# A change to a kernel

A Trainium2 kernel in raw Bass. Each change is traced through the code before it is run; then its result is given, and at the end why.

## The inputs

From the reference program:

~~~python
D_MODEL = 1024
BATCH = 1
SEQ = 512
DEPTH = 2
DEC_BATCH = 8
DEC_SEQ = 8
PAST_LEN = 256
PAGE_SIZE = 128
EPS = 1e-6
DN_HEADS = 4
DN_HEAD_DIM = 128
DN_WIDTH = DN_HEADS * DN_HEAD_DIM
CONV_WIDTH = 4
DN_CHUNK = 64
SWA_GROUPS = ((128, 1), (512, 4), (2048, 16))
N_SWA_GROUPS = len(SWA_GROUPS)
SWA_HEADS = 4
SWA_HEAD_DIM = 64
SWA_WIDTH = N_SWA_GROUPS * SWA_HEADS * SWA_HEAD_DIM
SWA_OUT = SWA_HEADS * SWA_HEAD_DIM
SWA_BLOCK = 128
ROPE_THETA = 10000.0
POOL_WINDOWS = (2, 4, 8, 16)
N_POOL_GROUPS = len(POOL_WINDOWS)
POOL_GROUP = 384
POOL_WIDTH = N_POOL_GROUPS * POOL_GROUP
POOL_BUF = max(POOL_WINDOWS) - 1
N_BRANCH = 3
IN_SIZES = (3 * DN_WIDTH, DN_WIDTH, DN_HEADS, DN_HEADS, 3 * SWA_WIDTH, POOL_WIDTH, N_BRANCH * D_MODEL)
IN_COLS = sum(IN_SIZES)
PEER_KEYS = 128
PEER_EXPERTS = PEER_KEYS * PEER_KEYS
PEER_HEADS = 8
PEER_TOPK = 16
PEER_DKEY = 256
PEER_BLOCK = 128
kernel_name = "hybrid_deltanet_dilated_pool_peer_step"
~~~

The reference program's inputs, by name, type and shape:

~~~text
x_prompt: float32 [1, 512, 1024]
x_sample: float32 [8, 8, 1024]
state_delta: float32 [2, 8, 4, 128, 128]
state_conv: float32 [2, 8, 3, 1536]
cache_win0: float32 [2, 8, 128, 2, 4, 64]
cache_win1: float32 [2, 8, 256, 2, 4, 64]
cache_win2: float32 [2, 8, 256, 2, 4, 64]
state_pool: float32 [2, 8, 15, 1536]
norm_mix: float32 [2, 1024]
w_in: float32 [2, 1024, 8968]
conv_w: float32 [2, 4, 1536]
a_log: float32 [2, 4]
dt_bias: float32 [2, 4]
dn_norm: float32 [2, 128]
w_pool: float32 [2, 4, 384, 384]
pool_scale: float32 [2, 1536]
w_branch: float32 [2, 2304, 1024]
w_out: float32 [2, 1024, 1024]
norm_ffn: float32 [2, 1024]
peer_query: float32 [2, 1024, 2048]
peer_subkeys: float32 [2, 2, 128, 128]
peer_up: float32 [2, 16384, 1024]
peer_down: float32 [2, 16384, 1024]
norm_final: float32 [1024]
~~~

## The kernel

This version passes the check below. Parts that the changes do not touch are left out, as marked.

~~~python
import math
import numpy as np
from contextlib import ExitStack
import concourse.bass as bass
from concourse import mybir
F32 = mybir.dt.float32
U32 = mybir.dt.uint32
ALU = mybir.AluOpType
ACT = mybir.ActivationFunctionType
AX = mybir.AxisListType
D = 1024
DEPTH = 2
SEQ, NB, NT = 512, 8, 8
PAST = 256
EPS = 1e-6
H, HD = 4, 128
QKV = 3 * H * HD
# ... lines 18 to 23 left out
PW = len(POOLS) * PG
PBUF = max(POOLS) - 1
# ... lines 26 to 32 left out
P = 128
TILES = 5
KT = D // P
NS = NB * NT
TOK = SEQ + NS
HALF = TOK // 2
ROWS = [P, P, P, P, NS]
LEVELS = 7
_names = {}
def fresh(name):
    _names[name] = _names.get(name, 0) + 1
    return f"{name}_{_names[name]}"
def cols(n):
    return slice(n * P, n * P + ROWS[n])
_at = 0
CONST = {}
# ... lines 49 to 55 stand in the diff
NEG = -1.0e30
def constants():
    c = np.zeros((P, N_CONST), np.float32)
    def put(name, a):
        o, n = CONST[name]
        c[: a.shape[0], o:o + n] = a.reshape(a.shape[0], -1)
    i = np.arange(P)
    same = (i[:, None] // NT == i[None, :] // NT) & (i[:, None] < NS) & (i[None, :] < NS)
    le = i[:, None] <= i[None, :]
    put("ident", np.eye(P))
    put("upper_p", le * 1.0)
    put("upper_s", (le & same) * 1.0)
    put("cap_p", np.where(le, 0.0, NEG))
    put("cap_s", np.where(le & same, 0.0, NEG))
    put("full_s", same * 1.0)
    lv = [((i[None, :] >> j) % 2 == 1) & ((i[:, None] >> j) == (i[None, :] >> j) - 1) for j in range(LEVELS)]
    put("levels", np.stack(lv, 1) * 1.0)
# ... lines 73 to 77 left out
    put("amask", np.where(np.concatenate(seg, 1), 0.0, NEG))
    t, quad = i[:, None] % NT, i[:, None] // 32
    seg = [np.arange(128)[None] >= t]
    for _, dil in GROUPS[1:]:
        seg.append((PAST + t - np.arange(PAST)[None]) % dil == 0)
    k = np.arange(32)[None]
    for _, dil in GROUPS:
        seg.append((quad == k // NT) & (k % NT <= t) & ((t - k % NT) % dil == 0))
    put("smask", np.where(np.concatenate(seg, 1), 0.0, NEG))
    inv = np.float32(10000.0) ** (-np.arange(32, dtype=np.float32) / np.float32(32))
    pos = np.concatenate([np.arange(SEQ), PAST + np.arange(NS) % NT, np.zeros(TILES * P - TOK)])
    ang = pos.astype(np.float32).reshape(TILES, P).T[:, :, None] * inv.astype(np.float32)
    put("cos", np.cos(ang))
    put("sin", np.sin(ang))
    cnt = [1.0 / np.minimum(float(w), np.arange(16) + 1.0) for w in POOLS]
# ... lines 93 to 98 stand in the diff
    def __init__(self, make, keep):
        self.loaded = make("loaded")
        self.loaded2 = make("loaded2")
        self.loaded3 = make("loaded3")
        self.map0 = make("map0")
        self.map1 = make("map1")
# ... lines 105 to 111 left out
        self.pe_a = make("pe_a")
        self.pe_b = make("pe_b")
# ... lines 114 to 117 left out
        self.act_b = make("act_b")
# ... lines 119 to 126 left out
        self.pool_a = make("pool_a")
# ... lines 128 to 154 left out
        self.u_copied = make("u_copied")
# ... lines 156 to 172 left out
        self.st_scaled = make("st_scaled")
# ... lines 174 to 185 left out
AT_MIX, AT_LATE, AT_WORK = 0, 8192, 16384
# ... lines 187 to 189 left out
        self.nc, self.at, self.end = nc, at, end
    def __call__(self, name, shape, dt=F32):
        at = self.at
# ... lines 193 to 204 left out
def bc(ap, dim, n):
    v = ap.unsqueeze(dim)
    shape = list(v.shape)
    shape[dim] = n
    return v.broadcast_to(shape)
def table(g, name, rows=P):
    o, n = CONST[name]
    return g.consts[0:rows, o:o + n]
def ident(g, rows=P):
    return table(g, "ident", rows)[:, 0:rows]
def layer(ap, l):
    names = " ".join(f"d{i}" for i in range(len(ap.shape) - 1))
    first = names.split(" ")[0]
    return ap[bass.ds(l, 1)].rearrange(f"a {names} -> (a {first}) {names[len(first) + 1:]}")
def clear_semaphores(nc, g):
    with nc.Block() as block:
        @block.gpsimd
        def _(pool):
            for first, last in g.runs:
                pool.sem_clear(range(first, last + 1))
def norm_stage(nc, g, gamma, rows, sb, transposed=True, sources=()):
    s = g.s
    gam, junk, ss = sb("gam", [P, D]), sb("junk", [P, D]), sb("ss", [P, 8])
    if True:
        with nc.Block() as block:
            @block.sync
            def _(sp):
                sp.dma_start(gam[:], gamma.broadcast_to([P, D])).then_inc(s.loaded, 16)
# ... lines 233 to 237 left out
            def _(act):
# ... lines 239 to 248 left out
                nc.scalar.activation(ss[:, 0:TILES], ss[:, 0:TILES], ACT.Sqrt).then_inc(s.act_b, 1)
                if transposed:
                    for u in range(2 * TILES):
                        n, half = u // 2, u % 2
                        act.wait_ge(s.pe_a, u + 1)
# ... lines 254 to 257 left out
            def _(dve):
# ... lines 259 to 263 left out
                dve.wait_ge(s.act_b, 1)
# ... lines 265 to 269 left out
            if transposed:
                @block.tensor
                def _(pe):
                    for u in range(2 * TILES):
                        n, half = u // 2, u % 2
# ... lines 275 to 281 left out
                        last.then_inc(s.pe_a, 1)
# ... lines 283 to 291 left out
        last = nc.tensor.matmul(part_b(g, u), weights(k), rhs(k)[:, HALF:TOK], start=k == 0, stop=k == nk - 1)
# ... lines 293 to 319 left out
def delta_stage(nc, g, t, o, l):
    w_in = layer(t["w_in"], l)
    sb = g.space(AT_LATE)
    zT, cc = sb("zT", [P, 4, TOK]), sb("cc", [P, 12, TOK])
# ... lines 324 to 328 left out
    first = inner.above()
# ... lines 330 to 335 left out
def delta_in(nc, g, t, o, l, w_in, zT, cc, vecs, ab, heads, ring, slabs, sb):
# ... lines 337 to 339 left out
    vrows, old, new = sb("vrows", [61, P]), sb("old", [24, QKV]), sb("new", [27, QKV])
# ... lines 341 to 343 left out
    with nc.Block() as block:
        @block.sync
        def _(sp):
            load_slabs(sp, g, ring, slabs, ahead=2)
            sp.wait_ge(s.act_d, 1)
            sp.dma_start(layer(o["conv_p"], l).rearrange("b j c -> (b j) c"), new[0:3]).then_inc(s.stored, 16)
            sp.dma_start(layer(o["conv_s"], l).rearrange("b j c -> (b j) c"), new[3:27]).then_inc(s.stored, 16)
# ... lines 351 to 353 left out
        def _(pe):
            for u in range(16):
# ... lines 356 to 360 left out
                if u % 4 == 3:
                    pe.wait_ge(s.pe_a, u + 1)
                    pe.sem_inc(s.slab_free, 1)
                if u == 0:
# ... lines 365 to 368 left out
                    last.then_inc(s.pe_b, 1)
# ... lines 370 to 377 left out
                if 0 <= c < NORMED:
# ... lines 379 to 381 left out
                    else:
                        pe.wait_ge(s.act_b, 2)
                    nc.tensor.matmul(g.ps[:, 7, :], ones[:], sq[:, c % 4, 0:SEQ], start=True, stop=True)
                    nc.tensor.matmul(g.ps[:, 5, 0:NS], ones[:], sq[:, c % 4, SEQ:TOK], start=True, stop=True).then_inc(s.pe_e, 1)
# ... lines 386 to 397 left out
        def _(act):
# ... lines 399 to 403 left out
            act.dma_start(heads[:, 0:4], t["a_log"][bass.ds(l, 1)].broadcast_to([P, 4])).then_inc(s.loaded3, 16)
            act.dma_start(heads[:, 4:8], t["dt_bias"][bass.ds(l, 1)].broadcast_to([P, 4])).then_inc(s.loaded3, 16)
            for u in range(16):
                act.wait_ge(s.pe_a, u + 1)
                if u < 12:
                    nc.scalar.copy(ext[:, u, CONV - 1:CONV - 1 + HALF], part_a(g, u)).then_inc(s.act_a, 1)
                else:
                    nc.scalar.activation(zT[:, u - 12, 0:HALF], part_a(g, u), ACT.Silu).then_inc(s.act_a, 1)
                    act.wait_ge(s.dve_a, 2 * (u + 1))
                    nc.scalar.activation(zT[:, u - 12, HALF:TOK], zT[:, u - 12, HALF:TOK], ACT.Silu).then_inc(s.link_act, 1)
                if u == 0:
                    act.wait_ge(s.pe_b, 1)
                    nc.scalar.copy(vecs[:, 0:61], g.ps[:, 5, 0:61]).then_inc(s.act_b, 1)
                    nc.scalar.copy(samples[:, :, :, 0:CONV - 1],
                                   g.ps[:, 5, 64:352].rearrange("p (c b j) -> p c b j", c=12, b=NB)).then_inc(s.act_b, 1)
                c = u - 1
                if 0 <= c < 12:
                    act.wait_ge(s.dve_c, c + 1)
                    nc.scalar.activation(cc[:, c, :], cc[:, c, :], ACT.Silu).then_inc(s.act_c, 1)
                if 0 <= c < NORMED:
# ... lines 424 to 426 left out
                    nc.scalar.activation(sq[:, c % 4, :], cc[:, c, :], ACT.Square).then_inc(s.act_e, 1)
# ... lines 428 to 430 left out
                if u == 14:
                    act.wait_ge(s.pe_d, 1)
                    nc.scalar.copy(new[:].rearrange("p (j c) -> p j c", j=3), g.ps[0:27, 5:8, :]).then_inc(s.act_d, 1)
        @block.vector
        def _(dve):
            link = Link(dve, s.link_dve)
            def convolve(c):
                dve.wait_ge(s.act_a, c + 1)
                dve.wait_ge(s.act_b, 2)
# ... lines 440 to 457 left out
            for u in range(16):
                dve.wait_ge(s.pe_a, u + 1)
# ... lines 460 to 462 left out
                else:
                    nc.vector.tensor_copy(zT[:, u - 12, HALF:TOK], part_b(g, u)).then_inc(s.dve_a, 2)
# ... lines 465 to 469 left out
                if 0 <= c < NORMED:
                    dve.wait_ge(s.pe_e, c + 1)
                    link(nc.vector.tensor_scalar(rn[:, c, 0:SEQ], g.ps[:, 7, :], EPS, None, ALU.add))
                    nc.vector.tensor_scalar(rn[:, c, SEQ:TOK], g.ps[:, 5, 0:NS], EPS, None, ALU.add).then_inc(s.dve_d, 1)
# ... lines 474 to 487 left out
def heads_of(a, n):
    r = ROWS[n]
    return a[0:r, n * 512:n * 512 + H * r].rearrange("p (h c) -> p h c", h=H)
SQ = 4 * 512 + H * NS
def delta_chunks(nc, g, t, o, l, zT, cc, vecs, ab, heads, gb, sb):
    s = g.s
    krow, vrow = sb("krow", [P, TILES, 512]), sb("vrow", [P, TILES, 512])
    dec, low, lowm, inv, invT, mid = (sb(n, [P, SQ]) for n in ("dec", "low", "lowm", "inv", "invT", "mid"))
    kbg = sb("kbg", [P, TILES, 512])
    st = sb("st", [P, H, NB, HD])
# ... lines 498 to 504 left out
    row = lambda a, n: a[0:ROWS[n], n, :].rearrange("p (h d) -> p h d", h=H)
    bank = lambda b, r, w: g.ps[0:r, b, 0:H * w].rearrange("p (h c) -> p h c", h=H)
# ... lines 507 to 523 left out
    with nc.Block() as block:
        @block.tensor
        def _(pe):
# ... lines 527 to 546 left out
            def mix(n, j):
# ... lines 548 to 555 left out
                last.then_inc(s.pe_a, 1)
            def update(n, j):
# ... lines 558 to 576 left out
                if j > 0:
# ... lines 578 to 582 left out
                    last.then_inc(s.pe_b, 1)
# ... lines 584 to 607 left out
        def _(act):
# ... lines 609 to 612 left out
            nc.scalar.activation(gb[:, :, 4:8], ab[:, :, 4:8], ACT.Exp, scale=-1.0).then_inc(s.act_b, 1)
            nc.scalar.activation(ab[:, :, 0:4], ab[:, :, 0:4], ACT.Ln, bias=1.0).then_inc(s.act_b, 1)
            for u in range(2 * TILES):
                n, v = u // 2, u % 2
                act.wait_ge(s.pe_e, u + 1)
                nc.scalar.copy((vrow if v else krow)[0:ROWS[n], n, :], g.ps[0:ROWS[n], u % 2, :]).then_inc(s.act_e, 1)
            for k, step in enumerate(steps):
                if k < TILES:
                    n, r = k, ROWS[k]
                    act.wait_ge(s.dve_d, n + 1)
                    nc.scalar.activation(heads_of(dec, n), heads_of(dec, n), ACT.Exp).then_inc(s.act_d, 1)
# ... lines 624 to 626 left out
                    nc.scalar.activation(egr[:, (n % 2) * 512:(n % 2) * 512 + H * r].rearrange("p (h c) -> p h c", h=H),
                                         bank(2, P, r), ACT.Exp).then_inc(s.act_c, 1)
                for n, j in step:
                    if j:
                        act.wait_ge(s.pe_a, mixed((n, j)))
                        if j > 1:
                            act.wait_ge(s.pe_b, mixed((n, j - 1)))
                        nc.scalar.copy(heads_of(mid, n), bank(mid_bank((n, j)), ROWS[n], ROWS[n])).then_inc(s.act_a, 1)
        @block.vector
        def _(dve):
# ... lines 637 to 643 left out
            dve.wait_ge(s.act_b, 2)
# ... lines 645 to 658 left out
            def products(n):
# ... lines 660 to 662 left out
                link(nc.vector.tensor_tensor(heads_of(low, n), heads_of(dec, n), bank(3, r, r), ALU.mult))
                link(nc.vector.tensor_tensor(heads_of(low, n), heads_of(low, n), bank(5, r, r), ALU.mult))
                nc.vector.tensor_tensor(heads_of(dec, n), heads_of(dec, n), bank(6, r, r), ALU.mult).then_inc(s.banks_read, 1)
# ... lines 666 to 670 left out
                else:
                    ins = nc.vector.tensor_copy(lastg[:, 16:48].rearrange("p (h b) -> p h b", h=H),
                                                e.rearrange("p h (b j) -> p h b j", j=NT)[:, :, :, NT - 1])
                link(ins)
                nc.vector.tensor_tensor(cc[:, 0:H, cols(n)], cc[:, 0:H, cols(n)], e, ALU.mult).then_inc(s.dve_c, 1)
            def update(n, j):
                r = ROWS[n]
                if j < LEVELS - 1:
# ... lines 679 to 681 left out
                    nc.vector.tensor_tensor(heads_of(inv, n), bc(ident(g, r), 1, H) if j == 0 else heads_of(inv, n),
                                            bank(inv_bank((n, j)), r, r), ALU.subtract).then_inc(s.inv_done, 1)
                if j > 0:
                    dve.wait_ge(s.pe_b, mixed((n, j)))
                    nc.vector.tensor_tensor(heads_of(invT, n), heads_of(invT, n), bank(invT_bank((n, j)), r, r), ALU.subtract
# ... lines 687 to 694 left out
        def _(pool):
            heads2 = lambda ap: ap.rearrange("b t v h d -> b t v (h d)")
            for i in range(3):
                src, dst = heads2(layer(t[f"cache_win{i}"], l)), heads2(layer(o[f"win{i}_s"], l))
                keep = min(GROUPS[i][0], PAST + NT)
                drop = src.shape[1] + NT - keep
                pool.dma_start(dst[:, 0:keep - NT], src[:, drop:]).then_inc(s.stored2, 16)
            def scale_rows(n):
# ... lines 703 to 705 left out
                nc.gpsimd.tensor_tensor(row(kbg, n), row(krow, n), bc(cl[0:r, n, 8:12], 2, HD), ALU.mult).then_inc(s.pool_a, 1)
                pool.wait_ge(s.pool_a, 2 * n + 1)
                nc.gpsimd.tensor_tensor(row(krow, n), row(krow, n), bc(cl[0:r, n, 4:8], 2, HD), ALU.mult).then_inc(s.pool_b, 1)
                nc.gpsimd.tensor_tensor(row(vrow, n), row(vrow, n), bc(gb[0:r, n, 4:8], 2, HD), ALU.mult).then_inc(s.pool_a, 1)
            for k, step in enumerate(steps):
                for n, j in step:
# ... lines 712 to 716 left out
                    else:
                        pool.wait_ge(s.pe_a, mixed((n, j - 1)))
                    nc.gpsimd.tensor_tensor(heads_of(lowm, n), heads_of(low, n), bc(level(n, j), 1, H), ALU.mult).then_inc(s.masked, 1)
                    if j == 0:
                        pool.wait_ge(s.masked, made((n, 0)))
                        nc.gpsimd.tensor_tensor(heads_of(invT, n), bc(ident(g, ROWS[n]), 1, H), heads_of(lowm, n), ALU.subtract
                                                ).then_inc(s.started, 1)
                if 0 <= k - 3 < TILES:
                    scale_rows(k - 3)
# ... lines 726 to 735 stand in the diff
    mean = cl[:].rearrange("p n c -> p (n c)")[:, 0:16].rearrange("p (n h) -> p n h", n=4)
    sd_out = layer(o["delta_s"], l)
    z_of = lambda n: zT[:, :, cols(n)]
    out_bank = lambda n: (3, 1)[n % 2]
    with nc.Block() as block:
        @block.sync
        def _(sp):
            for h in range(H):
                sp.dma_start(st[:, h], layer(t["state_delta"], l)[:, h].rearrange("b d e -> d b e")).then_inc(s.loaded, 16)
            sp.wait_ge(s.dve_b, 4)
            sp.dma_start(layer(o["delta_p"], l)[0].rearrange("h d e -> d h e"), state[:, 0]).then_inc(s.stored, 16)
            for h in range(H):
                sp.wait_ge(s.dve_c, 2 * h + 2)
                sp.dma_start(sd_out[:, h].rearrange("b d e -> d b e"), st[:, h]).then_inc(s.stored, 16)
            sp.wait_ge(s.stored, 16 * 5)
        @block.tensor
        def _(pe):
            def carried(n):
# ... lines 754 to 757 left out
                for h in range(H):
                    last = nc.tensor.matmul(g.ps[:, 2, h * P:(h + 1) * P], wT[:, n * 512 + h * P:n * 512 + (h + 1) * P],
# ... lines 760 to 763 left out
            def states(n):
                if n:
                    pe.wait_ge(s.dve_d, n)
                else:
                    pe.wait_ge(s.u_copied, 1)
                for h in range(H):
                    last = nc.tensor.matmul(g.ps[:, 4, h * P:(h + 1) * P], row(krow, n)[:, h], fresh_values(n)[:, h], start=True, stop=True)
                last.then_inc(s.pe_c, 1)
            def outputs(n):
# ... lines 773 to 776 left out
                for h in range(H):
                    if n:
                        nc.tensor.matmul(g.ps[:, out_bank(n), h * P:(h + 1) * P], qT(n, h), state[:, n % 2, h], start=True, stop=False)
                    last = nc.tensor.matmul(g.ps[:, out_bank(n), h * P:(h + 1) * P], heads_of(dec, n)[:, h], fresh_values(n)[:, h],
                                            start=n == 0, stop=True)
                last.then_inc(s.pe_d, 1)
            def turns(n):
                pe.wait_ge(s.normed, n + 1)
                if n:
                    pe.wait_ge(s.out_done, n)
                else:
                    pe.wait_ge(s.act_a, 5)
# ... lines 789 to 818 stand in the diff
                pe.wait_ge(s.dve_d, 3)
# ... lines 820 to 832 stand in the diff
                    if n >= 2:
                        pe.wait_ge(s.u_copied, n - 1)
                    for h in range(H):
                        last = nc.tensor.matmul(g.ps[:, 6 + n % 2, h * P:(h + 1) * P], heads_of(invT, n)[:, h], row(vrow, n)[:, h],
                                                start=True, stop=True)
                    last.then_inc(s.u_sum, 1)
                if n >= 2:
                    pe.wait_ge(s.act_a, n - 1)
                for h in range(H):
                    last = nc.tensor.matmul(g.ps[:, n % 2, h * r:(h + 1) * r], row(kbg, n)[:, h], heads_of(invT, n)[:, h],
                                            start=True, stop=True)
                last.then_inc(s.summed, 1)
            states(0)
            outputs(0)
            carried(1)
            states(1)
            sample_carried()
# ... lines 850 to 855 stand in the diff
            turns(1)
            carried(3)
            sample_outputs()
            states(3)
            outputs(3)
            turns(2)
            sample_states(0)
            sample_states(1)
            sample_squares()
            turns(3)
            for u in range(2, 2 * H):
# ... lines 867 to 886 stand in the diff
            def turned_w(n):
                act.wait_ge(s.summed, n + 1)
                r = ROWS[n]
                nc.scalar.mul(wT[:, n * 512:n * 512 + H * r], g.ps[:, n % 2, 0:H * r], -1.0).then_inc(s.act_a, 1)
            def squares(n):
                act.wait_ge(s.pe_d, n + 1)
# ... lines 893 to 896 left out
                last.then_inc(s.squared, 1)
            def roots(n):
                act.wait_ge(s.mean_in, n + 1)
                nc.scalar.activation(mean[:, n], mean[:, n], ACT.Sqrt).then_inc(s.rooted, 1)
            for n in range(TILES):
                turned_w(n)
# ... lines 903 to 916 stand in the diff
            act.wait_ge(s.dve_e, 1)
            nc.scalar.activation(rn, rn, ACT.Sqrt).then_inc(s.act_d, 1)
        @block.vector
        def _(dve):
            link = Link(dve, s.link_dve)
            def new_values(n):
                dve.wait_ge(s.x_sum, n)
                dve.wait_ge(s.u_copied, n + 1)
                if n >= 3:
                    dve.wait_ge(s.pe_d, n - 1)
                nc.vector.tensor_tensor(vnew[:, n % 2], u_rows[:, n], bank(2, P, HD), ALU.add).then_inc(s.dve_d, 1)
            def next_state(n):
# ... lines 929 to 932 left out
                if n == 0:
                    nc.vector.tensor_copy(to, bank(4, P, HD)).then_inc(s.dve_b, 1)
# ... lines 935 to 942 left out
            def means(n):
                dve.wait_ge(s.squared, n + 1)
                link(nc.vector.tensor_scalar(mean[:, n], mean[:, n], 1.0 / HD, EPS, ALU.mult, ALU.add))
                nc.vector.reciprocal(mean[:, n], mean[:, n]).then_inc(s.mean_in, 1)
            def scaled(n):
# ... lines 948 to 950 left out
                nc.vector.tensor_tensor(rows_out[:, n % 2].rearrange("p (h e) -> p h e", h=H), bank(out_bank(n), P, HD),
                                        bc(mean[:, n], 2, HD), ALU.mult).then_inc(s.normed, 1)
            def gated(n):
                dve.wait_ge(s.turned, n + 1)
                nc.vector.scalar_tensor_tensor(out=g.oa[:, :, cols(n)], in0=bank(0, P, P), scalar=vecs[:, 60:61], in1=z_of(n),
                                               op0=ALU.mult, op1=ALU.mult).then_inc(s.out_done, 1)
            def sample_state(u):
                h, half = u // 2, u % 2
                part = st[:, h, 4 * half:4 * half + 4]
                dve.wait_ge(s.st_scaled, h + 1)
                dve.wait_ge(s.pe_a, u + 1)
                nc.vector.tensor_tensor(part, part, g.ps[:, 5 + half, :].rearrange("p (b e) -> p b e", b=4), ALU.add).then_inc(s.dve_c, 1)
            for n in range(4):
                dve.wait_ge(s.u_sum, n + 1)
                nc.vector.tensor_copy(u_rows[:, n], bank(6 + n % 2, P, HD)).then_inc(s.u_copied, 1)
# ... lines 966 to 981 left out
            nc.vector.tensor_tensor(g.oa[:, :, cols(4)], bank(7, P, NS), z_of(4), ALU.mult).then_inc(s.link_dve, 1)
# ... lines 983 to 989 left out
            link(nc.vector.tensor_scalar(rn, g.ps[:, 2, 0:H * NS], 1.0 / HD, EPS, ALU.mult, ALU.add))
# ... lines 991 to 1004 left out
class Gates:
    def __init__(self, nc, g, t, l, sb):
# ... lines 1007 to 1009 left out
        self.ring, self.out = sb("gate_ring", [P, GATE_RING, KT, P]), sb("gate_out", [P, GATE_OUT, TOK])
# ... lines 1011 to 1019 left out
    def project(self, pe, v, bank=7, behind=0):
        nc, g, s = self.nc, self.g, self.g.s
        i, at = v // 2, v % 2 * HALF
# ... lines 1023 to 1026 left out
        for k in range(KT):
            last = nc.tensor.matmul(g.ps[:, bank, 0:HALF], self.ring[:, i % GATE_RING, k, :], g.hT[:, k, at:at + HALF],
                                    start=k == 0, stop=k == KT - 1)
        last.then_inc(s.gate_sum, 1)
    def copy(self, act, v, bank=7):
        g, s = self.g, self.g.s
        i, at = v // 2, v % 2 * HALF
        if v % 2 == 0 and (self.l or i >= GATE_OUT):
            act.wait_ge(s.gate_stored[i % GATE_OUT], 16 * (self.l * (GATE_UNITS // GATE_OUT) + i // GATE_OUT))
# ... lines 1036 to 1042 stand in the diff
    qkT = late("qkT", [P, 12, SEQ])
    vals_s, qkT_s = late("vals_s", [P, SW]), late("qkT_s", [P, 12, NS])
    gates = Gates(nc, g, t, l, sb)
    low = sb.above()
    vals = sb("vals", [P, 4, SW])
    window_in(nc, g, t, o, l, w_in, vals, vals_s, qkT, qkT_s, gates, sb.above())
    clear_semaphores(nc, g)
    places = g.space(AT_CACHES)
    caches = Caches(g, t, l, places)
    window_prompt(nc, g, l, vals, qkT, gates, caches, g.space(AT_PROMPT))
    clear_semaphores(nc, g)
    window_samples(nc, g, t, l, vals_s, qkT_s, gates, caches, low, places, g.space(AT_LATE + SLOT), slots)
# ... lines 1055 to 1057 left out
def window_in(nc, g, t, o, l, w_in, vals, vals_s, qkT, qkT_s, gates, sb):
# ... lines 1059 to 1062 left out
    half = lambda n, i: qk[0:ROWS[n], n, :].rearrange("p (h a d) -> p h a d", h=24, a=2)[:, :, i]
    trig = lambda name, n: bc(table(g, name, ROWS[n])[:, n * 32:(n + 1) * 32], 1, 24)
# ... lines 1065 to 1068 left out
    def store_rows(eng, kv, done):
        count = 0
        for i in range(3):
# ... lines 1072 to 1076 left out
            keep = min(GROUPS[i][0], PAST + NT)
            eng.dma_start(heads2(layer(o[f"win{i}_s"], l))[:, keep - NT:keep, kv], src(4)).then_inc(done, 16)
# ... lines 1079 to 1081 left out
    with nc.Block() as block:
# ... lines 1083 to 1088 left out
        def _(pool):
            for n in range(TILES):
                r = ROWS[n]
                pool.wait_ge(s.act_b, 3 * TILES + n + 1)
                if n >= 2:
                    pool.wait_ge(s.dve_a, 2 * (n - 1))
                nc.gpsimd.tensor_tensor(work(n, 2), half(n, 1), trig("sin", n), ALU.mult).then_inc(s.pool_a, 1)
                nc.gpsimd.tensor_tensor(work(n, 3), half(n, 1), trig("cos", n), ALU.mult).then_inc(s.pool_a, 1)
# ... lines 1097 to 1101 left out
        def _(pe):
            for i in range(6):
                slab_ready(pe, g, i)
                w = slab_view(ring, i, KT, WB)
                for n in range(TILES):
                    u = i * TILES + n
                    if u >= 4:
                        pe.wait_ge(s.act_b, u - 3)
# ... lines 1110 to 1117 left out
                    last.then_inc(s.pe_a, 1)
                    if i == 5:
                        pe.wait_ge(s.dve_a, 2 * n + 2)
                        for j in range(3):
# ... lines 1122 to 1128 left out
                            last.then_inc(s.pe_b, 1)
                if i < 5:
                    pe.wait_ge(s.pe_a, (i + 1) * TILES)
                    pe.sem_inc(s.slab_free, 1)
        @block.scalar
        def _(act):
            for i in range(6):
                for n in range(TILES):
                    u, r = i * TILES + n, ROWS[n]
                    act.wait_ge(s.pe_a, u + 1)
                    dst = qk[0:r, n, i * WB:(i + 1) * WB] if i < 4 else value(n)[:, (i - 4) * WB:(i - 3) * WB]
                    if n < 4:
                        nc.scalar.copy(dst, g.ps[0:r, u % 4, 0:WB]).then_inc(s.act_b, 1)
                    else:
                        nc.scalar.copy(dst[:, 0:WB // 2], g.ps[0:NS, u % 4, 0:WB // 2]).then_inc(s.link_act, 1)
                        nc.scalar.copy(dst[:, WB // 2:WB], g.ps[NS:P, u % 4, 0:WB // 2]).then_inc(s.act_b, 1)
                    for j in range(3 if i == 5 else 0):
                        v = 3 * n + j
                        act.wait_ge(s.pe_b, v + 1)
                        nc.scalar.copy(turned(n)[:, 4 * j:4 * j + 4, :],
                                       g.ps[:, 4 + v % 4, :].rearrange("p (k c) -> p k c", k=4)[:, :, 0:ROWS[n]]).then_inc(s.act_c, 1)
            act.wait_ge(s.act_b, 6 * TILES)
            store_rows(act, 1, s.values_stored)
        @block.vector
        def _(dve):
            link = Link(dve, s.link_dve)
            for n in range(TILES):
                dve.wait_ge(s.act_b, 3 * TILES + n + 1)
                link(nc.vector.tensor_tensor(work(n, 0), half(n, 0), trig("cos", n), ALU.mult))
                link(nc.vector.tensor_tensor(work(n, 1), half(n, 0), trig("sin", n), ALU.mult))
                dve.wait_ge(s.pool_a, 2 * n + 2)
                nc.vector.tensor_tensor(half(n, 0), work(n, 0), work(n, 2), ALU.subtract).then_inc(s.dve_a, 1)
                nc.vector.tensor_tensor(half(n, 1), work(n, 1), work(n, 3), ALU.add).then_inc(s.dve_a, 1)
SEG = (0, 256, 768, 1280)
LEN_S = (128, 256, 256)
def window_prompt(nc, g, l, vals, qkT, gates, caches, sb):
# ... lines 1165 to 1171 left out
        out, at = [], 0
# ... lines 1173 to 1179 left out
    with nc.Block() as block:
# ... lines 1181 to 1189 left out
        def _(pe):
            quad = [0]
            def scores(u):
# ... lines 1193 to 1197 left out
                last.then_inc(s.pe_a, 1)
            def weigh(u):
# ... lines 1200 to 1203 left out
                for q in range(0, len(tiles), 4):
                    if quad[0] >= 2:
                        pe.wait_ge(s.act_b, quad[0] - 1)
# ... lines 1207 to 1209 left out
                    last.then_inc(s.pe_b, 1)
# ... lines 1211 to 1214 left out
                pe.wait_ge(s.act_b, quad[0])
# ... lines 1216 to 1227 left out
        def _(act):
# ... lines 1229 to 1236 left out
            for u in range(len(units)):
# ... lines 1238 to 1244 left out
                for q in range(0, count, 4):
                    m = min(4, count - q)
                    act.wait_ge(s.pe_b, quad + 1)
                    nc.scalar.copy(pT[:, u % 2, q:q + m, :], g.ps[:, 3 + quad % 2, 0:m * P].rearrange("p (k c) -> p k c", k=m)
                                   ).then_inc(s.act_b, 1)
# ... lines 1250 to 1252 left out
        def _(dve):
            link = Link(dve, s.link_dve)
            def first(u):
                n, h = units[u]
                seg, w = segments(n)
                dve.wait_ge(s.pe_a, u + 1)
# ... lines 1259 to 1286 left out
S_CACHED, S_OWN = 5 * P, QUAD * NT
S_WIDTH = S_CACHED + 3 * S_OWN
S_UNITS = [(half, pair) for half in range(2) for pair in range(2)]
# ... lines 1290 to 1292 left out
class Caches:
# ... lines 1294 to 1301 left out
    def load_values(self, sp, half, sem):
# ... lines 1303 to 1310 left out
def window_samples(nc, g, t, l, vals_s, qkT_s, gates, caches, low, high, late, slots):
# ... lines 1312 to 1321 left out
    with nc.Block() as block:
# ... lines 1323 to 1329 left out
        def _(sp):
            for b in range(KEY_RING, NB):
                sp.wait_ge(s.pe_a, (10 * (b - KEY_RING) + 9) // 4 + 1)
# ... lines 1333 to 1337 left out
        def _(pe):
            def keys(q):
# ... lines 1340 to 1347 left out
                last.then_inc(s.pe_a, 1)
            def gate(i):
                gates.project(pe, first_gate + i, gate_bank(i), 1 if gate_bank(i - 1) != gate_bank(i) and i > 9 else 0)
            def scores(u):
                half, pair = S_UNITS[u]
                bank = score_bank(u)
                if pair == 0:
                    pe.wait_ge(s.act_a, 5 * (half + 1))
                    pe.wait_ge(s.dve_a, 5 * (half + 1))
# ... lines 1357 to 1371 left out
                last.then_inc(s.pe_b, 1)
            def turn(u):
                half = S_UNITS[u][0]
                bank, own = score_bank(u), slice(half * S_OWN, (half + 1) * S_OWN)
# ... lines 1376 to 1382 left out
            def values(u):
                half, pair = S_UNITS[u]
                own = slice(half * S_OWN, (half + 1) * S_OWN)
# ... lines 1386 to 1437 left out
        def _(act):
            def keys(q):
                act.wait_ge(s.pe_a, q + 1)
                if q == 10:
                    act.wait_ge(s.pe_b, 2)
                nc.scalar.copy(key_group(q), g.ps[:, 0, :].rearrange("p (k c) -> p k c", k=4)).then_inc(s.act_a, 1)
            def gate(i):
                gates.copy(act, first_gate + i, gate_bank(i))
            def exps(u):
                act.wait_ge(s.dve_e, u + 1)
                nc.scalar.activation(sc[:, u % 2], sc[:, u % 2], ACT.Exp, bias=stat[:, u % 2, 1:2], scale=SD ** -0.5,
                                     accum_out=stat[:, u % 2, 2:3]).then_inc(s.act_b, 1)
            def turned(u):
# ... lines 1451 to 1453 left out
                nc.scalar.copy(pT[:, u % 2, 0:4], g.ps[:, score_bank(u), :].rearrange("p (k c) -> p k c", k=4)).then_inc(s.act_c, 1)
# ... lines 1455 to 1483 left out
        def _(dve):
            link = Link(dve, s.link_dve)
            def keys(q):
                dve.wait_ge(s.pe_a, q + 1)
                if q == 11:
                    dve.wait_ge(s.pe_b, 2)
                nc.vector.tensor_copy(key_group(q), g.ps[:, 1, :].rearrange("p (k c) -> p k c", k=4)).then_inc(s.dve_a, 1)
            def first(u):
                bank = score_bank(u)
                dve.wait_ge(s.pe_b, u + 1)
                if u >= 2:
                    dve.wait_ge(s.pe_d, u - 1)
                nc.vector.tensor_tensor(sc[:, u % 2, 0:512], g.ps[:, bank, :], mask[:, 0:512], ALU.add).then_inc(s.dve_b, 1)
# ... lines 1497 to 1501 left out
            def normalise(u):
                dve.wait_ge(s.act_b, u + 1)
                link(nc.vector.reciprocal(stat[:, u % 2, 3:4], stat[:, u % 2, 2:3]))
                nc.vector.tensor_scalar(sc[:, u % 2], sc[:, u % 2], stat[:, u % 2, 3:4], None, ALU.mult).then_inc(s.dve_d, 1)
            def turned(u):
                half, bank = S_UNITS[u][0], score_bank(u) + 1
                own = slice(half * S_OWN, (half + 1) * S_OWN)
# ... lines 1509 to 1511 left out
                nc.vector.tensor_copy(pT[:, u % 2, 4], g.ps[:, bank, 0:P]).then_inc(s.link_dve, 1)
                link.n += 1
                nc.vector.tensor_copy(pT[own, u % 2, 5:8], g.ps[own, bank, P:4 * P].rearrange("p (k c) -> p k c", k=3)).then_inc(s.dve_c, 1)
                dve.wait_ge(s.link_dve, link.n)
            def out(u):
                half, pair = S_UNITS[u]
# ... lines 1518 to 1530 left out
            for a in range(2):
                rows = slice(a * SD, (a + 1) * SD)
                nc.vector.tensor_copy(apart[rows, :, :, a], qkT_s[rows, 0:6, :].rearrange("p c (b t) -> p c b t", b=NB)).then_inc(s.copied, 1)
# ... lines 1534 to 1568 left out
def pool_stage(nc, g, t, o, l, oc, slots, merge):
# ... lines 1570 to 1575 left out
    new, old = high("new", [PBUF + NS, PW]), high("old", [NB * PBUF, PW])
# ... lines 1577 to 1585 left out
    with nc.Block() as block:
        @block.sync
        def _(sp):
# ... lines 1589 to 1592 left out
            sp.dma_start(pool_s[:, 0:PBUF - NT], layer(t["state_pool"], l)[:, NT:PBUF]).then_inc(s.stored, 16)
# ... lines 1594 to 1605 left out
            sp.dma_start(pool_p[0], new[0:PBUF]).then_inc(s.stored, 16)
            for b in range(NB):
                sp.dma_start(pool_s[b, PBUF - NT:], new[PBUF + b * NT:PBUF + (b + 1) * NT]).then_inc(s.stored, 16)
            sp.wait_ge(s.stored, 16 * (2 + NB))
        @block.gpsimd
        def _(pool):
# ... lines 1612 to 1614 left out
            for k in range(G):
# ... lines 1616 to 1619 left out
                nc.gpsimd.tensor_copy(tail[:, i, :, 0:PBUF], ext[:, i, :, UP - PBUF:UP]).then_inc(s.pool_a, 1)
                nc.gpsimd.tensor_copy(tail[:, i, :, PBUF:].rearrange("p c (b j) -> p c b j", b=NB),
                                      ext[:, i, :, UP:UW].rearrange("p c (b j) -> p c b j", b=NB)[:, :, :, PBUF:]).then_inc(s.pool_a, 1)
        @block.tensor
        def _(pe):
            def old_rows(k):
# ... lines 1626 to 1635 left out
                last.then_inc(s.pe_b, 1)
            def tails(k):
                pe.wait_ge(s.pool_a, 2 * k + 2)
# ... lines 1639 to 1654 left out
            def raw(p):
# ... lines 1656 to 1668 left out
                last.then_inc(s.pe_a, 1)
                if p % 4 == 3:
                    pe.wait_ge(s.pe_a, p + 1)
# ... lines 1672 to 1687 left out
        def _(act):
            def raw(p):
                k, c = p // 3, unit(p)[1]
                if k >= 2:
                    act.wait_ge(s.dve_c, 3 * (k - 1))
                    act.wait_ge(s.pool_a, 2 * (k - 1))
# ... lines 1694 to 1782 left out
class Output:
# ... lines 1784 to 1797 left out
    def bank(self, n, i):
        return 7 if n == 4 else 4 + 2 * (n % 2) + i
# ... lines 1800 to 1907 left out
        parts, at = [], 0
# ... lines 1909 to 1918 left out
        self.top, self.at = sb("top", [P, 2, TOPK]), sb("at", [P, 2, TOPK], U32)
        self.atf, self.best = sb("atf", [P, 2, TOPK]), sb("best", [P, TOPK])
        self.pos, self.two = sb("pos", [P, TOPK], U32), sb("two", [P, 2, TOPK], U32)
# ... lines 1922 to 2224 left out
def build(nc, t, o):
    with ExitStack() as ctx:
        g = State()
        sb = lambda name, shape, dt=F32: ctx.enter_context(nc.sbuf_tensor(fresh(name), shape, dt))
# ... lines 2229 to 2237 left out
        g.runs, first = [], numbers[0]
        for a, b in zip(numbers, numbers[1:] + [None]):
            if b != a + 1:
                g.runs.append((first, a))
                first = b
# ... lines 2243 to 2245 left out
        g.before = sb("before", [P, 1])
# ... lines 2247 to 2249 left out
        g.ps = ctx.enter_context(nc.psum_tensor("ps", [P, 8, 512], F32))
# ... lines 2251 to 2316 left out
~~~

## The check

Each version is built for the chip and then run in the instruction-level simulator with its race detector on. The run must end, and the outputs must be finite and agree with the reference within bounds. A version can fail by a data race, a semaphore race, a deadlock, NaN or inf, wrong values, a read of memory that it has not written, or a refusal by the build. The simulator fills memory that was never written with NaN and refuses most reads of bytes that still belong to an earlier tile. The race detector takes semaphore waits and drains, with what follows from them, as order. Queue order serves between TensorE's matmuls and transposes, except in the row-tile case below; on another engine it does not order a compute instruction's write after an earlier compute instruction's read, whatever the distance. It also counts as data races, when nothing orders them, two engines on one PSUM bank and 32-partition quadrant, reads included; two matmuls from different row tiles of one tiling mode into one bank and quadrant; and two Pool instructions in which different Q7 cores both read or both write the same 16 partitions, the cores being counted from each operand's start partition. A wait on an engine's compute instruction covers its earlier compute instructions. Most reads of SBUF or PSUM bytes last written under another tensor's name are refused, padding included.

## Change 1, to the kernel above

~~~diff
--- before.py
+++ after.py
@@ -49,7 +49,7 @@
 for _name, _n in (("ident", P), ("upper_p", P), ("upper_s", P), ("cap_p", P), ("cap_s", P),
                   ("full_s", P), ("levels", LEVELS * P), ("amask", 256 + 512 + 512), ("smask", 736),
                   ("cos", TILES * 32), ("sin", TILES * 32), ("count", len(POOLS) * 16), ("iota", TOPK),
-                  ("own", NB), ("ident2", NS)):
+                  ("own", NB), ("ident2", NS), ("select", 2 * NS)):
     CONST[_name] = (_at, _n)
     _at += _n
 N_CONST = _at
@@ -93,6 +93,9 @@
     put("count", np.tile(np.stack(cnt)[None], (P, 1, 1)))
     put("iota", np.tile(np.arange(TOPK, dtype=np.float32), (P, 1)))
     put("ident2", i[:, None] % NS == np.arange(NS)[None])
+    token = np.arange(NS)
+    first = 32 * (token % 32 // NT) + token % NT
+    put("select", np.stack([(i[:, None] == first + 24 * a) & (token // 32 == a) for a in range(2)], 1) * 1.0)
     put("own", (i[:, None] // NT == np.arange(NB)[None]) * 1.0)
     return c
 class Semaphores:
@@ -726,10 +729,13 @@
     clear_semaphores(nc, g)
     state = low[:, 0:1024].rearrange("p (i h e) -> p i h e", i=2, h=H)
     vnew = low[:, 1024:2048].rearrange("p (i h e) -> p i h e", i=2, h=H)
-    ws = low[:, 2048:2048 + H * NS].rearrange("p (h c) -> p h c", h=H)
+    carried_rows, query_rows = vrow[:, 0:2], vrow[:, 2:4]
+    select = table(g, "select").rearrange("p (a c) -> p a c", a=2)
+    window = lambda half, c: slice((half * 4 + c) * NT - 24 * half, (half * 4 + c) * NT - 24 * half + 32)
+    sample_bank = (5, 7)
     u_rows = inv[:, 0:2048].rearrange("p (n h e) -> p n h e", n=4, h=H)
     sample_new = kbg[0:NS, 4].rearrange("p (h e) -> p h e", h=H)
-    kdm = lowm[0:NS, 0:2048].rearrange("p (i b d) -> p i b d", i=2, b=NB)
+    spread_new = lowm[0:NS, 0:2048].rearrange("p (h b e) -> p h b e", h=H, b=4)
     rows_out = kbg[:, 0:2]
     sq, rn, junk = kbg[:, 2, 0:H * NS], kbg[:, 3, 0:H * NS], kbg[:, 3, H * NS:H * NS + HD]
     wT = mid
@@ -789,30 +795,36 @@
                 for h in range(H):
                     last = nc.tensor.transpose(g.ps[:, 0, h * P:(h + 1) * P], rows_out[:, n % 2, h * HD:(h + 1) * HD], ident(g))
                 last.then_inc(s.turned, 1)
+            def sample_rows(of):
+                for half in range(2):
+                    for h in range(H):
+                        for c in range(4):
+                            last = nc.tensor.matmul(g.ps[32 * c:32 * c + 32, sample_bank[half], h * P:(h + 1) * P], of(h)[:, window(half, c)],
+                                                    st[:, h, 4 * half + c], start=True, stop=True)
+                last.then_inc(s.pe_b, 1)
             def sample_carried():
                 pe.wait_ge(s.loaded, 64)
                 pe.wait_ge(s.act_a, 5)
+                pe.wait_ge(s.u_copied, 4)
+                sample_rows(lambda h: wT[:, 2048 + h * NS:2048 + (h + 1) * NS])
+            def sample_queries():
+                pe.wait_ge(s.act_b, 2)
+                sample_rows(lambda h: cc[:, h, SEQ:TOK])
+            def sample_values():
+                for half in range(2):
+                    nc.tensor.matmul(g.ps[0:NS, 6, :], select[:, half], carried_rows[:, half], start=half == 0, stop=False)
                 for h in range(H):
-                    for b in range(NB):
-                        c = h * NS + b * NT
-                        last = nc.tensor.matmul(g.ps[:, 5, c:c + NT], st[:, h, b], wT[:, 2048 + c:2048 + c + NT], start=True, stop=True)
-                last.then_inc(s.pe_b, 1)
-            def sample_values():
-                pe.wait_ge(s.act_b, 1)
-                pe.wait_ge(s.u_copied, 3)
-                for h in range(H):
-                    nc.tensor.matmul(g.ps[0:NS, 6, h * P:(h + 1) * P], heads_of(invT, 4)[:, h], row(vrow, 4)[:, h], start=True, stop=False)
-                    last = nc.tensor.matmul(g.ps[0:NS, 6, h * P:(h + 1) * P], ws[:, h], ident(g), start=False, stop=True)
+                    last = nc.tensor.matmul(g.ps[0:NS, 6, h * P:(h + 1) * P], heads_of(invT, 4)[:, h], row(vrow, 4)[:, h], start=False,
+                                            stop=h == H - 1)
                 last.then_inc(s.pe_b, 1)
             def sample_outputs():
-                pe.wait_ge(s.act_b, 2)
-                pe.wait_ge(s.u_copied, 4)
+                pe.wait_ge(s.act_b, 5)
                 for h in range(H):
                     c = h * NS
                     nc.tensor.matmul(g.ps[:, 7, c:c + NS], sample_new[:, h], heads_of(dec, 4)[:, h], start=True, stop=False)
-                    for b in range(NB):
-                        last = nc.tensor.matmul(g.ps[:, 7, c + b * NT:c + (b + 1) * NT], st[:, h, b], cc[:, h, SEQ + b * NT:SEQ + (b + 1) * NT],
-                                                start=False, stop=b == NB - 1)
+                    for half in range(2):
+                        last = nc.tensor.matmul(g.ps[:, 7, c:c + NS], query_rows[:, half, h * P:(h + 1) * P], select[:, half],
+                                                start=False, stop=half == 1)
                 last.then_inc(s.pe_b, 1)
             def sample_squares():
                 pe.wait_ge(s.act_c, 1)
@@ -820,13 +832,12 @@
                 nc.tensor.matmul(g.ps[:, 2, 0:H * NS], g.ones[:], sq, start=True, stop=True).then_inc(s.pe_e, 1)
             def sample_states(u):
                 h, half = u // 2, u % 2
-                pe.wait_ge(s.pool_a, h + 1)
+                own = slice(32 * half, 32 * half + 32)
+                pe.wait_ge(s.pool_a, half + 1)
                 if u >= 2:
                     pe.wait_ge(s.dve_c, u - 1)
-                for b in range(4):
-                    last = nc.tensor.matmul(g.ps[:, 5 + half, b * P:(b + 1) * P], kdm[:, h % 2, 4 * half + b], sample_new[:, h],
-                                            start=True, stop=True)
-                last.then_inc(s.pe_a, 1)
+                nc.tensor.matmul(g.ps[:, 5 + half, :], krow[own, 4, h * HD:(h + 1) * HD], spread_new[own, h].rearrange("p b e -> p (b e)"),
+                                 start=True, stop=True).then_inc(s.pe_a, 1)
             for n in range(TILES):
                 r = ROWS[n]
                 if n < 4:
@@ -850,6 +861,7 @@
             outputs(1)
             turns(0)
             carried(2)
+            sample_queries()
             sample_values()
             states(2)
             outputs(2)
@@ -867,20 +879,23 @@
                 sample_states(u)
         @block.gpsimd
         def _(pool):
-            def spread(h):
-                nc.gpsimd.tensor_tensor(kdm[:, h % 2], bc(row(krow, 4)[:, h], 1, NB), bc(table(g, "own", NS), 2, HD), ALU.mult
+            def spread(half):
+                own = slice(32 * half, 32 * half + 32)
+                belongs = table(g, "own", NS)[own, 4 * half:4 * half + 4]
+                new = sample_new[own].unsqueeze(2).broadcast_to([32, H, 4, HD])
+                nc.gpsimd.tensor_tensor(spread_new[own], new, belongs.unsqueeze(1).unsqueeze(3).broadcast_to([32, H, 4, HD]), ALU.mult
                                         ).then_inc(s.pool_a, 1)
             def decayed(h):
                 k = 16 + h * NB
                 nc.gpsimd.tensor_tensor(st[:, h], st[:, h], bc(lastg[:, k:k + NB], 2, HD), ALU.mult).then_inc(s.st_scaled, 1)
+            pool.wait_ge(s.pe_b, 2)
+            decayed(0)
+            decayed(1)
+            pool.wait_ge(s.act_b, 5)
             spread(0)
             spread(1)
-            pool.wait_ge(s.pe_b, 3)
-            for h in range(H):
-                decayed(h)
-                if h + 2 < H:
-                    pool.wait_ge(s.pe_a, 2 * h + 2)
-                    spread(h + 2)
+            decayed(2)
+            decayed(3)
         @block.scalar
         def _(act):
             link = Link(act, s.link_act)
@@ -903,14 +918,18 @@
             squares(0)
             roots(0)
             act.wait_ge(s.pe_b, 1)
-            nc.scalar.copy(ws, bank(5, P, NS)).then_inc(s.act_b, 1)
+            for half in range(2):
+                nc.scalar.copy(carried_rows[:, half], g.ps[:, sample_bank[half], :]).then_inc(s.act_b, 1)
             squares(1)
             roots(1)
             act.wait_ge(s.pe_b, 2)
+            for half in range(2):
+                nc.scalar.copy(query_rows[:, half], g.ps[:, sample_bank[half], :]).then_inc(s.act_b, 1)
+            act.wait_ge(s.pe_b, 3)
             nc.scalar.copy(sample_new, bank(6, NS, HD)).then_inc(s.act_b, 1)
             squares(2)
             roots(2)
-            act.wait_ge(s.pe_b, 3)
+            act.wait_ge(s.pe_b, 4)
             nc.scalar.activation(sq, g.ps[:, 7, 0:H * NS], ACT.Square).then_inc(s.act_c, 1)
             squares(3)
             roots(3)
@@ -1036,7 +1055,7 @@
         act.wait_ge(s.gate_sum, self.l * 2 * GATE_UNITS + v + 1)
         self.nc.scalar.copy(self.out[:, i % GATE_OUT, at:at + HALF], g.ps[:, bank, 0:HALF]).then_inc(s.gate_copied, 1)
 AT_CACHES = AT_WORK + 7296
-AT_PROMPT = AT_WORK + 22168
+AT_PROMPT = AT_WORK + 22000
 def window_stage(nc, g, t, o, l, slots):
     w_in = layer(t["w_in"], l)
     late, sb = g.space(AT_LATE), g.space(AT_WORK)
~~~

### Trace

1. Hunks in order.
- CONST: table "select", 2·NS = 128 columns more.
- constants(): fills "select" as [P, 2, 64].
- Aliases: `ws` and `kdm` go. New are `carried_rows` = vrow tiles 0,1, `query_rows` = vrow tiles 2,3, `window`, banks (5, 7), and `spread_new` on lowm[0:64, 0:2048].
- PE: `sample_rows` writes banks 5 and 7, four quadrants each. `sample_carried` gains `u_copied` 4. `sample_queries` is new. `sample_values` (bank 6), `sample_outputs` (bank 7) and `sample_states` (banks 5, 6) are rewritten.
- PE order: `sample_queries()` stands before `sample_values()`.
- Pool: `spread(half)`, waits pe_b 2 and act_b 5.
- ACT: four copies out of banks 5 and 7; pe_b waits 3 and 4.
- `AT_PROMPT` falls by 168.

2. Windows and select. `window(0,c)` starts at 8c, width 32, at most 24:56. Sequence c sits at local 0..7, so partition 32c+j. `window(1,c)` starts at 8+8c, at most 32:64. Sequence 4+c has tokens from 32+8c, local offset 24, so partition 32c+24+j. Select gives `first + 24*a` for tokens with `token // 32 == a`. Token 45: first = 32·1+5 = 37, plus 24 = 61; window(1,1) starts at 16, 45−16 = 29, 32+29 = 61. They agree. All 128 partitions and 512 columns of both banks are written, so the copies read nothing unwritten, and the unselected rows are finite and multiplied by 0.

3. `sample_rows` operands. lhsT is [128, 32], rhs [128, 128], output at partitions 0, 32, 64, 96. The Trainium skill, TensorE: Matmul & The Clock Gate, gives 0/32/64/96 as column positions taken from the output's start partition. All have K = 128, one row tile. Each is start and stop together, so cleared bits cost nothing.

4. Counters. pe_b: carried 1, queries 2, values 3, outputs 4. act_b: carried copies 1, 2; query copies 3, 4; `sample_new` 5. PE waits act_b 2, then 5; ACT waits pe_b 1, 2, 3, 4; Pool waits pe_b 2 and act_b 5. All are reachable. The DVE waits for its bank 7 reads (lines 966 to 989) are left out. If they wait on act_c or a later PE count they still hold; the printed lines do not say.

5. Overwriting vrow. Tiles 0..3 are read by the u_sum matmuls, before `sample_carried` on PE. ACT writes after pe_b 1, which covers them. Tile 4 stays untouched for `sample_values`. Bank 7 was read by DVE for u_rows (n = 1, 3); `pe.wait_ge(s.u_copied, 4)` closes that and also covers bank 6, so the removed waits 3 and 4 are replaced.

6. `sample_values` has no wait of its own. It reads `carried_rows`, covered by `pe.wait_ge(s.act_b, 2)` in `sample_queries` just ahead. In bank 6 the first matmul starts over 512 columns on quadrants 0, 1 and sets all bits; the second and the four head matmuls accumulate. The sum is right. ACT meanwhile reads banks 5 and 7 only.

7. `sample_outputs`. act_b 5 covers the query copies out of bank 7 and `sample_new`. Per head, the K = 64 matmul starts over 64 columns and two K = 128 matmuls add. The next head's start clears bits of a finished group only. K = 64 and K = 128 are different tiling modes, and the check counts only row tiles of one mode.

8. Pool. `decayed(0)` writes st after pe_b 2; the last PE read of st is now in `sample_queries`, so it is covered. `spread` reads `sample_new` after act_b 5. lowm was last used before `clear_semaphores` and keeps its name. In `spread(half)` out is [32, H, 4, HD], and both inputs broadcast to it. `own[token, 4·half+b]` is the right mask.

9. Do the two spreads conflict on Q7 cores? They are consecutive, with no wait between them. The check counts cores from each operand's start partition, and counts a race where different cores both read or both write the same 16 partitions. `spread(0)` touches partitions 0..31, `spread(1)` 32..63, in all three operands: disjoint. The decays touch st only, from partition 0, so core k holds block k in each. No Pool instruction in this block reads the constants or kbg from another start. The question closes.

10. `sample_states(u)`: K = 32 at partitions 32·half, output all 128 partitions of bank 5+half. Row tile 0 writes bank 5, row tile 32 writes bank 6: never one bank within that mode. For u = 2, `dve_c` ≥ 1 covers DVE's read of bank 5 for u = 0; u = 7 waits 6, covering u = 5 on bank 6. For u = 0, pool_a 1 follows act_b 5, which covers ACT's reads of banks 5 and 6. Earlier K = 64 writes to bank 6 are ordered by the same chain. Values: the sum over 32 tokens of krow[token, d]·new[token, e]·own gives each sequence's update, with column order (b e) as `sample_state` reads it. DVE adds after `st_scaled` h+1 and pe_a u+1, still one increment per u.

11. Cycle test. PE: `sample_carried` needs u_copied 4, given by DVE's first loop from u_sum alone. ACT: squares(0) needs pe_d 1, roots(0) needs mean_in 1, then pe_b 1, copies, squares(1) (pe_d 2, from `outputs(1)`), roots(1), pe_b 2. `sample_queries` needs act_b 2, which ACT gives before squares(1). `turns(0)` needs normed 1, after rooted 1. `sample_outputs` needs act_b 5, after roots(1) and pe_b 3, both earlier on PE; mean_in 2 needs squared 2 only, as far as printed. Pool needs nothing later than act_b 5. The removed `pe_a` waits went with the kdm ring. No cycle shows.

12. Semaphore ambiguity: act_b, pe_b, pool_a and st_scaled each have one incrementing engine in this block.

13. Space. The constants grow by 128 columns, 512 bytes per partition in fp32. `AT_PROMPT` moves 168 units down, which suits a work area shrunk by that growth. Whether it now overlaps the `Caches` region from `AT_CACHES` (14704 units of room against 14872) depends on the sizes in lines 1294 to 1301, which are left out, as are the ends of the other stages' spaces. The total cannot be formed.

14. Weighing. No printed line gives a certain fault. The riskiest new access is the bank 5/6 write of `sample_states(0)` and (1) from two row tiles; it closes by `5 + half` and `pe.wait_ge(s.pool_a, half + 1)` behind `pool.wait_ge(s.act_b, 5)`. Remaining risks are the unseen DVE wait for bank 7, the moved `AT_PROMPT`, and the builder's treatment of outputs at partition 96 and of four-dimensional broadcasts on Pool. The forecast is a pass.

Verdict before the run: it passes the check (chance of passing: 66 in 100).

### Result

The version failed with a data race.

~~~text
RaceCondition: Serialization hazard (Pool instruction with Q7 core 2 reading SBUF partitions 32-47 then Pool instruction with Q7 core 0 reading SBUF partitions 32-47): the earlier instruction is Pool instruction #65 and engine Pool is only synchronized with Pool instructions through #63 when the current instruction issues; two Q7 cores both reading, or both writing, the same 16 SBUF partitions at the same time can corrupt data and hang the Pool engine (seen on trn2 hardware). Make the Pool engine wait for the earlier instruction's completion before it issues the current one.
Earlier instruction:
I-2566 :  PL TensorTensor out=[dt.float32@st_1_1089_set+1024:[[4096, 128], [1, 1024]]] in=[dt.float32@st_1_1089_set+1024:[[4096, 128], [1, 1024]], dt.float32@lastg_1_1091_set+24:[[48, 128], [1, 8], [0, 128]]] op=AluOpType.mult  update:S[st_scaled]++1
Current instruction:
I-2569 :  PL TensorTensor out=[dt.float32@lowm_1_1084_set+73728:[[2304, 32], [1, 2048]]] in=[dt.float32@kbg_1_1088_set+83968:[[2560, 32], [128, 4], [0, 4], [1, 128]], dt.float32@consts_sb_1_set+141044:[[4280, 32], [0, 4], [1, 4], [0, 128]]] op=AluOpType.mult  update:S[pool_a]++1
~~~

## Trying a fix

The earlier instruction, #65, is `decayed(1)`: `lastg` offset 24 is 16 + 1·8. Its operands start at partition 0, so Q7 core 2 has partitions 32-47. The current one is `spread(1)`: `lowm` offset 73728 is 32·2304, so core 0 has 32-47. Step 9 compared spread with spread and decay with decay, never one with the other. Waiting for `act_b` 5 completes no decay, and Pool is synchronized only through #63. The slicing by `own` for half 1 set this off. `decayed(2)` right after `spread(1)` repeats the clash in reverse. A repair must make Pool wait for `st_scaled` 2 before `spread(1)` and for `pool_a` 2 after it. `spread(0)` starts at partition 0 and needs neither; the other printed Pool computations start there too.

~~~diff
--- before.py
+++ after.py
@@ -894,5 +894,7 @@
             pool.wait_ge(s.act_b, 5)
             spread(0)
+            pool.wait_ge(s.st_scaled, 2)
             spread(1)
+            pool.wait_ge(s.pool_a, 2)
             decayed(2)
             decayed(3)
~~~

`st_scaled` 2 covers both early decays, and `pool_a` 2 covers both spreads before the late decays. Each wait counts increments already issued by Pool itself, so no cycle arises; later `st_scaled` increments are issued after the wait, and `pool_a` ends at 2. The tiles and spaces are untouched. What remains is a second fault that the first hid: the left-out DVE wait for bank 7, or the moved `AT_PROMPT`. A pass is likely. Chance of passing: 85 in 100.

The patched version passed the check.

The run confirms that `pool.wait_ge(s.st_scaled, 2)` and `pool.wait_ge(s.pool_a, 2)` cure the fault, though the patched version was not run on a chip. No run tested either wait alone. The try's "A repair must" is too strong: another order was open, with all four decays before `spread(1)` and one wait for `st_scaled` 4 between them. The pass also showed no second fault behind the first. The patch gives up the overlap of `spread(1)` with the decays on either side. "the other printed Pool computations start there too" is partly a guess: `work(n, 2)` and `level(n, j)` are defined in left-out lines.

## Why change 1 failed

The deciding rule comes from the check and the message: Q7 cores are counted from each operand's start partition, and two different cores that both read, or both write, the same 16 partitions conflict when no completion wait or drain separates them, whatever the tensor. Before the change, the operands of `spread` and `decayed` all started at partition 0, so each block of partitions belonged to the same core in both, and no wait was needed between them on that account.

The message reports corruption and hangs seen on trn2.

The trace in hindsight. Step 9 asked the right question and closed it wrongly. It dismissed the decays with "The decays touch st only, from partition 0, so core k holds block k in each", as if a conflict needed a shared tensor. The check's wording names only "the same 16 partitions". The step never listed the cores of `spread(1)`: core 0 takes partitions 32-47 and core 1 takes 48-63, against cores 2 and 3 in `decayed`.

"Touch st only" is also false: the decays read `lastg`. If "another start" means other than partition 0, "No Pool instruction in this block reads the constants or kbg from another start" is false too, since `spread(1)` reads both from partition 32.

Step 14 therefore named the wrong riskiest access, and its "No printed line gives a certain fault" is false under the check's rule. None of the risks that it left open stopped the patched version.

In step 6, "ACT meanwhile reads banks 5 and 7 only" is unsupported: `squares(1)` stands between the two pairs of copies, and its wait for `pe_d` points to a read of output bank 1, though its body is left out. Such a read would not touch bank 6.

To carry over. When a change adds or moves a Pool compute instruction, alters the start partition of one of its operands, or removes a wait beside it, list core against 16-partition block, reads and writes apart, for it and for every Pool compute instruction before and after it that no completion wait or drain separates, whichever tensors they touch. The conflict is a block that different cores both read or both write; a start other than 0 is harmless where the cores agree.
